# A change to a kernel

A Trainium2 kernel in raw Bass. Each change is traced through the code before it is run; then its result is given, and at the end why.

## The inputs

From the reference program:

~~~python
D_MODEL = 2048
BATCH = 1
SEQ = 256
DEPTH = 1
GRID_W = 64
CTX_LEN = 256
EPS = 1e-6
A_WIDTH = D_MODEL // 2
A_HEAD = 64
A_HEADS = A_WIDTH // A_HEAD
A_DECAY_RANK = 64
A_ICLR_RANK = 64
A_LN_EPS = 64e-5
B_WIDTH = D_MODEL // 2
B_HEADS = 4
B_KEY = B_WIDTH // 2
B_DK = B_KEY // B_HEADS
B_DV = B_WIDTH // B_HEADS
B_GATE_RANK = 16
B_GATE_NORM = 16.0
B_CHUNK = 64
IN_SIZES = (3 * A_WIDTH, A_WIDTH, 2 * A_DECAY_RANK, 2 * A_ICLR_RANK,
            B_KEY, B_KEY, B_WIDTH, B_WIDTH, 2 * B_GATE_RANK, D_MODEL, D_MODEL)
P_IN = 3 * A_WIDTH + A_WIDTH + 2 * A_DECAY_RANK + 2 * A_ICLR_RANK + 2 * B_KEY + 2 * B_WIDTH + 2 * B_GATE_RANK + 2 * D_MODEL
_first_inputs = first_inputs
_narrow_inputs = first_inputs
DEPTH_2 = 2
HEAD_DIM = 128
ROPE_THETA = 10000.0
NORM_EPS = 1e-6
A_HEADS_2 = 8
A_WIDTH_2 = A_HEADS_2 * HEAD_DIM
DIL_CONFIGS = ((128, 1), (512, 4), (2048, 16))
B_VDIM = 2 * HEAD_DIM
B_WIDTH_2 = B_HEADS * B_VDIM
Q_BLOCK = 128
C_HEADS = D_MODEL // HEAD_DIM
def setup_inputs(seed=0):
    out = dict(first_inputs(seed))
    for name, value in second_inputs(seed + 1).items():
        if name != "x":
            out[name + "_2"] = value
    return out
def setup_inputs(seed=0):
    import zlib
    import numpy as np
    out = dict(_drawn_inputs(seed))
    spreads = {}
    factors = {'norm_ab_2': 4.393, 'subln_ab_2': 8.0, 'norm_c_2': 8.0, 'final_norm_2': 2.84}
    for name, (base, spread) in spreads.items():
        noise = np.random.default_rng([zlib.crc32(name.encode()), seed]).standard_normal(out[name].shape)
        drawn = base * np.exp(spread * noise) if base else spread * noise
        out[name] = __import__('jax').numpy.asarray(drawn.astype(out[name].dtype))
    for name, factor in factors.items():
        out[name] = (out[name] * factor).astype(out[name].dtype)
    return out
~~~

## The kernel

This version passes the check below. Parts that the changes do not touch are left out, as marked.

~~~python
import itertools
import math
from contextlib import ExitStack
import concourse.bass as bass
from concourse import mybir
F32 = mybir.dt.float32
F32R = mybir.dt.float32r
ALU = mybir.AluOpType
ACT = mybir.ActivationFunctionType
AX = mybir.AxisListType
P = 128
T = 256
KT = 16
UK = 8
RING = 4
LEAD = 3
DEEP = 8
C = 64
EPS = 1e-6
# ... lines 20 to 24 left out
U_MOD = 64
U_LORA, U_PAIR, U_GLA, U_MERGE, U_OUT, U_HEAD, U_DIFF = 6, 8, 12, 6, 2, 8, 16
# ... lines 27 to 47 left out
CN = {}
# ... lines 49 to 53 left out
NCN = _n
CN2 = {"cos": slice(0, 512), "sin": slice(512, 1024), "dil": slice(1024, 1024 + 384), "caus": slice(1408, 1408 + 384)}
NCN2 = 1408 + 384
def build(nc, stream, xT, par, pair_par, gk_w, consts, consts2, outT):
    ctx = ExitStack()
    with ctx:
        def sb(name, cols, dt=F32, parts=P):
            return ctx.enter_context(nc.sbuf_tensor(name, [parts, cols], dt))
        def sem(name):
            return ctx.enter_context(nc.semaphore(name))
        raw = [sb(f"raw{r}", UK * P).ap().rearrange("p (k n) -> p k n", k=UK) for r in range(RING)]
        whi = [sb(f"whi{r}", UK * P, F32R).ap().rearrange("p (k n) -> p k n", k=UK) for r in range(RING)]
        wlo = [sb(f"wlo{r}", UK * P, F32R).ap().rearrange("p (k n) -> p k n", k=UK) for r in range(RING)]
        acts = sb("acts", 4 * KT * T, F32R).ap().rearrange("p (b s k t) -> p b s k t", b=2, s=2, k=KT)
        ahi, alo = acts[:, 0], acts[:, 1]
        cns = sb("cns", NCN)
        pv = sb("pv", NPV)
        ident = cns[:, CN["ident"]]
        meanw = cns[:, CN["mean"]]
        headw = cns[:, CN["head"]]
# ... lines 74 to 80 stand in the diff
            def __init__(self, handle, base, per, trips):
                self.sem, self.base, self.end = handle, base, base + per * trips
            def wait(self, eng, value):
                eng.wait_ge(self.sem, value + self.base)
        def counts(phase, spec, trips):
            out = {}
            for word in spec.split():
                name, _, per = word.partition(":")
                if free:
                    handle, base = free.pop(0)
# ... lines 91 to 102 left out
        def retire(old):
            free.extend((c.sem, c.end) for c in old.values())
        raw_in = [sem(f"raw_in{r}") for r in range(RING)]
        mod_used = sem("mod_used")
        hi_done = sem("hi_done")
        lo_done = sem("lo_done")
        unit_used = sem("unit_used")
        def load_unit(sp, slot, unit):
            sp.dma_start(raw[slot].rearrange("p k n -> p (k n)"), stream[bass.ds(unit, 1)].rearrange("a p n -> (a p) n")
                         if not isinstance(unit, int) else stream[unit]).then_inc(raw_in[slot], 16)
        def split_hi(act, slot, s):
            if isinstance(s, int):
                rounds = s // RING + 1
            else:
                i, per, k = s
                rounds = i * (per // RING) + k // RING + 1
                s = i * per + k
            act.wait_ge(raw_in[slot], rounds * 16)
            if not isinstance(s, int) or s >= RING:
                act.wait_ge(unit_used, s - (RING - 1))
            nc.scalar.activation(whi[slot], raw[slot], ACT.Copy).then_inc(hi_done, 1)
        def split_lo(pool, slot, s):
            if not isinstance(s, int):
                i, per, k = s
                s = i * per + k
            pool.wait_ge(hi_done, s + 1)
            if not isinstance(s, int) or s >= RING:
                pool.wait_ge(unit_used, s - (RING - 1))
            nc.gpsimd.tensor_tensor(wlo[slot], raw[slot], whi[slot].bitcast(F32), ALU.subtract).then_inc(lo_done, 1)
        def mm_unit(pe, slot, s, out, sel, k0, first, last):
            pe.wait_ge(lo_done, s + 1)
# ... lines 134 to 139 left out
            return ins.then_inc(unit_used, 1)
# ... lines 141 to 147 left out
        def mm_wide(pe, slot, s, bank, hl, k0, first, last, tile_ready=None):
            pe.wait_ge(lo_done, s + 1)
            both_parts = ps[:, bank, :].rearrange("p (b t) -> p b t", b=2)
            ins = None
            for k in range(UK):
                if tile_ready is not None:
                    tile_ready(k0 + k)
                nc.tensor.matmul(both_parts, whi[slot][:, k, :], hl[:, :, k0 + k, :], start=first and k == 0, stop=False)
                ins = nc.tensor.matmul(ps[:, bank, 0:T], wlo[slot][:, k, :], hl[:, 0, k0 + k, :], start=False,
                                       stop=last and k == UK - 1)
            return ins.then_inc(unit_used, 1)
        def mm_wide_tile(pe, base, i, per, k, bank, hl):
            mm_wide(pe, (base + k) % RING, i * per + (base + k), bank, hl, 0, True, False)
            return mm_wide(pe, (base + k + 1) % RING, i * per + (base + k + 1), bank, hl, UK, False, True)
        both = slice(0, 2)
        work_stack = ctx.enter_context(ExitStack())
        LWA = work_stack.enter_context(nc.sbuf_tensor("LWA", [P, 2, 512], F32))
# ... lines 165 to 188 stand in the diff
        s_xn = sem("s_xn")
# ... lines 190 to 309 stand in the diff
                                               rstd[:, T * s:T * s + T], ALU.mult, ALU.mult).then_inc(s_xn, 1)
        def dve_hl(dve, k):
            for s in range(2):
                dve.wait_ge(s_xn, 2 * k + s + 1)
                dve.wait_ge(s_hhi, 2 * k + s + 1)
# ... lines 315 to 422 stand in the diff
            a = place[0]
            place[0] += cols
            assert place[0] <= WORK, place[0]
            return W[:, a:a + cols]
# ... lines 427 to 481 left out
        def sp_pairs(sp):
            for i in range(PAIRS):
                if i < 2:
                    sp.dma_start(params[i], pair_par[i]).then_inc(R["pst_in"].sem, 16)
                for n in range(U_PAIR):
                    s = pair_unit(i, n)
                    sp.wait_ge(lo_done, s - RING + 1)
# ... lines 489 to 509 left out
        def pieces(pe, s, out, sel, k0, per):
            pe.wait_ge(lo_done, s + 1)
            for k in range(UK):
# ... lines 513 to 516 left out
                if k == UK - 1:
                    ins.then_inc(unit_used, 1)
# ... lines 519 to 711 left out
        def pe_scan(pe, i, feed):
# ... lines 713 to 729 left out
            for q in range(8):
# ... lines 731 to 765 left out
                if q < 7:
                    for d, h, tile, b, a, e, cols in both_ways(q):
                        ins = nc.tensor.matmul(ps[side(h), 4 + d, 0:C], BT[side(b), d, tile, side(h)], UU[side(b), side(h)],
                                               start=False, stop=True, skip_group_check=True)
                    ins.then_inc(R["s_mm"].sem, 1)
                    taken_in(q + 1).then_inc(R["taken"].sem, 1)
                if q >= 4:
                    R["rho_mm"].wait(pe, i * 4 + q - 3)
                    apart(pe)
                    for d, h, tile, b, a, e, cols in both_ways(q):
                        nc.tensor.matmul(ps[side(h), 6 + d, cols], VT[side(b), tile, side(h)], BKR5[side(b), h, 1, d, tile],
                                         start=False, stop=False, skip_group_check=True)
                        ins = nc.tensor.matmul(ps[side(h), 6 + d, cols], UU[side(b), side(h)], BKR5[side(b), h, 0, d, tile],
                                               start=False, stop=q == 7, skip_group_check=True)
                    if q == 7:
                        ins.then_inc(R["out_mm"].sem, 1)
                if q == 2 and j < PAIRS:
                    pe_knorm(pe, j)
                fill(fills[q][2])
# ... lines 785 to 794 stand in the diff
                next(first)
            pe_knorm(pe, 0)
            for _ in first:
# ... lines 798 to 805 left out
        def act_hi(act, j, n):
            s = pair_unit(j, n)
            split_hi(act, s % RING, s)
        def act_tanh_w(act, j):
            if j:
                R["xtf"].wait(act, j * 2)
            for d in range(2):
                R["lora_mm"].wait(act, j * 4 + d + 1)
                nc.scalar.activation(turns[j % 2][:, d, :], ps[:, 6 + d, :], ACT.Tanh, bias=hpar[:, d:d + 1],
                                     scale=0.5).then_inc(R["tw_ok"].sem, 1)
        def act_tanh_a(act, j):
            for d in range(2):
                R["lora_mm"].wait(act, j * 4 + 2 + d + 1)
                nc.scalar.activation(TA[:, d, :], ps[:, 6 + d, :], ACT.Tanh, bias=hpar[:, 2 + d:3 + d],
                                     scale=0.5).then_inc(R["ta_ok"].sem, 1)
        def act_pad_k(act, j):
            act.wait_ge(unit_used, pair_unit(j, 2))
            if j:
                R["conv_v"].wait(act, j * 12)
            nc.scalar.activation(padk[:, 1:5, 1:65], image(1), ACT.Copy).then_inc(R["pad_k"].sem, 1)
            nc.scalar.activation(padc[:, 1:257], ps[:, 1, T:], ACT.Copy).then_inc(R["pad_k"].sem, 1)
        def act_pad_r(act, j):
            act.wait_ge(unit_used, pair_unit(j, 4))
            if j:
                R["conv_r"].wait(act, j * 9)
            nc.scalar.activation(padr[:, 1:5, 1:65], image(0), ACT.Copy).then_inc(R["pad_r"].sem, 1)
        def act_pad_v(act, j):
            act.wait_ge(unit_used, pair_unit(j, 6))
            R["conv_k"].wait(act, j * 12 + 12)
            nc.scalar.activation(padk[:, 1:5, 1:65], image(1), ACT.Copy).then_inc(R["pad_v"].sem, 1)
            nc.scalar.activation(padc[:, 1:257], ps[:, 1, T:], ACT.Copy).then_inc(R["pad_v"].sem, 1)
        def act_exp_neg(act, j):
# ... lines 838 to 840 left out
            nc.scalar.activation(KA, CW, ACT.Exp, scale=-1.0).then_inc(R["exps"].sem, 1)
        def act_exp(act, j):
            R["exps"].wait(act, j * 2 + 1)
            nc.scalar.activation(CW, CW, ACT.Exp).then_inc(R["exps"].sem, 1)
        def act_ksq(act, j):
            R["kk"].wait(act, j + 1)
            nc.scalar.activation(halves[j % 2], kkn, ACT.Square).then_inc(R["kksq"].sem, 1)
        def act_ysum(act, i):
            R["out_mm"].wait(act, i + 1)
            nc.scalar.activation(ysum, ps[:, 6, 0:T], ACT.Copy).then_inc(R["ys1"].sem, 1)
        def act_square(act, i):
            R["dev_ok"].wait(act, i + 1)
            nc.scalar.activation(ytmp, ydev, ACT.Square, scale=0.125).then_inc(R["dsq"].sem, 1)
        def act_norm_ln(act, j):
            R["nrm_mm"].wait(act, j + 1)
            nc.scalar.activation(halves[j % 2], ps[:, 0, :], ACT.Ln, bias=kst_[:, 0:1]).then_inc(R["lnn"].sem, 1)
        def act_norm_exp(act, j):
            R["lnn"].wait(act, j + 1)
            nc.scalar.activation(halves[j % 2], halves[j % 2], ACT.Exp, scale=-0.5).then_inc(R["rsn"].sem, 1)
        def act_var_ln(act, i, bank=0):
            R["var_mm"].wait(act, i + 1)
            nc.scalar.activation(yrs, ps[:, bank, T:], ACT.Ln, bias=kst_[:, 1:2]).then_inc(R["lnv"].sem, 1)
        def act_var_exp(act, i):
            R["lnv"].wait(act, i + 1)
            nc.scalar.activation(yrs, yrs, ACT.Exp, scale=-0.5).then_inc(R["rsv"].sem, 1)
        def act_inverse(act, i):
            def turned(lv, d):
                R["t_mm"].wait(act, i * 10 + (lv - 1) * 2 + d + 1)
                nc.scalar.activation(XT[:, d, :], ps[:, 6, :], ACT.Copy).then_inc(R["xt_ev"].sem, 1)
            def token_beta(d):
                R["bt_mm"].wait(act, i * 2 + d + 1)
                nc.scalar.activation(tok1[:, 512 * d:512 * d + 512], ps[:, 7, :], ACT.Copy).then_inc(R["bt_ok"].sem, 1)
            def token_key(d):
                R["kt_mm"].wait(act, i * 2 + d + 1)
                nc.scalar.activation(tok2[:, 512 * d:512 * d + 512], ps[:, 7, :], ACT.Copy).then_inc(R["kt_ok"].sem, 1)
            if i:
                act_ysum(act, i - 1)
            act.wait_ge(unit_used, pair_unit(i, 8))
            R["z_ok"].wait(act, i)
            nc.scalar.activation(zt, ps[:, 0, 0:T], ACT.Copy).then_inc(R["zc"].sem, 1)
# ... lines 881 to 913 left out
            nc.scalar.activation(zs, zt, ACT.Tanh, scale=0.5).then_inc(R["tz"].sem, 1)
            turned(5, 0)
            R["vt_mm"].wait(act, i + 1)
            nc.scalar.activation(VT, ps[:, 7, :].rearrange("p (c f) -> p c f", c=4), ACT.Copy).then_inc(R["vt_ok"].sem, 1)
# ... lines 918 to 1290 left out
        rsg = area(256)
        DEC = area(16).rearrange("p (d c) -> p d c", d=2)
        gkw_all, gkw, gbias = kck, pad0[:, 0:256], pad0[:, 256:260]
        gmask = cns[:, CN["gmask"]].rearrange("p (d t) -> p d t", d=2)
# ... lines 1295 to 1303 stand in the diff
        G = counts("g", names, GH)
        y16 = W[:, 0:KT * T].rearrange("p (k t) -> p k t", k=KT)
        Y_PARTS = (slice(0, 4), slice(4, 8), slice(8, 12), slice(12, 14), slice(14, 16))
# ... lines 1307 to 1310 left out
        def y_high(act, n):
            k = Y_PARTS[n]
            nc.scalar.activation(ahi[:, 1, k, :], y16[:, k, :], ACT.Copy).then_inc(M["yhi"].sem, 1)
        def y_low(dve, n):
            k = Y_PARTS[n]
            M["yhi"].wait(dve, n + 1)
            nc.vector.tensor_tensor(alo[:, 1, k, :], y16[:, k, :], ahi[:, 1, k, :].bitcast(F32), ALU.subtract)\
# ... lines 1318 to 1338 left out
        def pe_gla(pe, feed):
            for i in range(GH):
# ... lines 1341 to 1404 left out
                for q in range(8):
                    if q < 6:
                        addition(q + 1)
                    if q >= 4:
                        G["st_ok"].wait(pe, i * 14 + 2 * q)
                        for d in range(2):
                            c = ORDER[d][q]
                            for m in range(2):
                                o = m * T + C * c
                                ins = nc.tensor.matmul(ps[:, 0, o:o + C], SG[:, q % 2, d, m * P:m * P + P],
                                                       QD[:, d, C * c:C * c + C], start=False, stop=q == 7 and d == 1,
                                                       skip_group_check=True)
# ... lines 1417 to 1421 left out
                G["sq"].wait(pe, i + 1)
# ... lines 1423 to 1425 left out
        def act_gla(act):
            for i in range(GH):
# ... lines 1428 to 1431 left out
                def values(n):
                    act.wait_ge(unit_used, S_GLA + i * U_GLA + (2, 10)[n])
                    if i:
                        G["vt_mm"].wait(act, i)
                    nc.scalar.activation(VF[:, 512 * n:512 * n + 512], ps[:, (1, 3)[n], :], ACT.Copy).then_inc(G["vf_ok"].sem, 1)
# ... lines 1437 to 1449 left out
                nc.scalar.activation(GE, GE, ACT.Exp, scale=-1.0).then_inc(G["gexp"].sem, 1)
                G["gexp"].wait(act, i + 1)
                nc.scalar.activation(GE, GE, ACT.Ln, bias=kst_[:, 2:3]).then_inc(G["gln"].sem, 1)
# ... lines 1453 to 1457 left out
                nc.scalar.activation(QD, GC[:, :, 0:T], ACT.Exp, scale=1.0 / 16).then_inc(G["eq"].sem, 1)
                nc.scalar.activation(KI, GC[:, :, 0:T], ACT.Exp, scale=-1.0 / 16).then_inc(G["ekn"].sem, 1)
                for d in range(2):
                    end = GC[:, d, (C - 1 if d == 0 else 0)::C]
                    nc.scalar.activation(DEC[:, d, :], end, ACT.Exp, scale=1.0 / 16).then_inc(G["dec"].sem, 1)
                G["dif"].wait(act, 2 * i + 2)
                nc.scalar.activation(KS, KS, ACT.Exp, scale=1.0 / 16).then_inc(G["eks"].sem, 1)
# ... lines 1465 to 1476 left out
                act.wait_ge(unit_used, S_GLA + i * U_GLA + 12)
                for n in range(2):
                    nc.scalar.activation(zg[:, T * n:T * n + T], z_held(i, n), ACT.Tanh, scale=0.5).then_inc(G["tz"].sem, 1)
# ... lines 1480 to 1482 left out
                nc.scalar.activation(VTG.rearrange("p c f -> p (c f)"), ps[:, 5:7, :].rearrange("p b n -> p (b n)"),
                                     ACT.Copy).then_inc(G["vt_ok"].sem, 1)
# ... lines 1485 to 1490 left out
                nc.scalar.activation(sqg, ps[:, 0, :], ACT.Square).then_inc(G["sq"].sem, 1)
# ... lines 1492 to 1759 left out
                            .then_inc(N["sq"].sem, 2)
                        ins.then_inc(N["sq"].sem, 1)
                    else:
                        ins.then_inc(N["sq"].sem, 3)
# ... lines 1764 to 1798 left out
                                .then_inc(N["half"].sem, 1)
# ... lines 1800 to 1802 left out
                            nc.vector.tensor_tensor(x, ps[:, bank + n, 0:T], x, ALU.add).then_inc(N["half"].sem, 1)
# ... lines 1804 to 1837 left out
        SC = P ** -0.5
# ... lines 1839 to 1941 left out
        def head_phase(name, base, heads, maskname, y0, out, ready, scale, pe_between, residual):
# ... lines 1943 to 2021 left out
            def dve_(dve):
                def body(i, first=False):
                    if not first:
                        A["done"].wait(dve, i)
                    for b in range(2):
                        half = slice(T * b, T * b + T)
                        A["copy"].wait(dve, 4 * i + b + 1)
                        parts_sum(dve, rot[:, half], b).then_inc(A["part"].sem, 1)
# ... lines 2030 to 2039 left out
                    parts_sum(dve, vf, 2).then_inc(A["part"].sem, 1)
# ... lines 2041 to 2064 left out
                    parts_sum(dve, zz, 7).then_inc(A["part"].sem, 1)
# ... lines 2066 to 2093 left out
        def diff_phase(name, base, heads, y0, scale):
# ... lines 2095 to 2101 left out
            def pe_(pe):
                def unit(i, k, k0):
                    mm_wide(pe, (base + k) % RING, i * U_DIFF + (base + k), 0, acts[:, :, 0], k0, k0 == 0, k0 > 0)
                def body(i, more):
                    def tile(k):
                        mm_wide_tile(pe, base, i, U_DIFF, k, k // 2 % 4, acts[:, :, 0])
                    def wide(k, k0):
# ... lines 2109 to 2145 left out
                    B["sq"].wait(pe, i + 1)
# ... lines 2147 to 2156 left out
            def act_(act):
                with act.Fori(0, heads) as i:
# ... lines 2159 to 2161 left out
                    def turned(n):
                        act.wait_ge(unit_used, i * U_DIFF + (base + 2 * n + 2))
                        B["qk"].wait(act, 4 * i)
                        parts_copy(act, rot2[:, n // 2, n % 2 * T:n % 2 * T + T], n).then_inc(B["copy"].sem, 1)
                        B["part"].wait(act, 8 * i + n + 1)
# ... lines 2167 to 2169 left out
                    def copied(held, n):
                        act.wait_ge(unit_used, i * U_DIFF + (base + 2 * n + 2))
                        parts_copy(act, held[:, n % 2 * T:n % 2 * T + T], n % 4).then_inc(B["copy"].sem, 1)
                    def exps(b):
                        for k in range(2):
                            B["nm"].wait(act, 4 * i + 2 * b + k + 1)
                            n = 2 * b + k
                            nc.scalar.activation(rows(sm2[:, b], k), rows(sm2[:, b], k), ACT.Exp, bias=sx2[:, 4 + n:5 + n],
                                                 scale=SC, accum_out=sx2[:, 8 + n:9 + n]).then_inc(B["p"].sem, 1)
# ... lines 2179 to 2199 left out
                    nc.scalar.activation(pt, ps[:, 6, 0:3 * P], ACT.Copy).then_inc(B["pt_ok"].sem, 1)
# ... lines 2201 to 2203 left out
                    nc.scalar.activation(zt2, zz2, ACT.Tanh, scale=0.5).then_inc(B["tz"].sem, 1)
                    B["o_mm"].wait(act, i + 1)
                    nc.scalar.activation(yv2, ps[:, 4, :], ACT.Square).then_inc(B["sq"].sem, 1)
# ... lines 2207 to 2211 left out
                    nc.scalar.activation(rs2, rs2, ACT.Exp, scale=-0.5).then_inc(B["rs"].sem, 1)
# ... lines 2213 to 2217 left out
            def dve_(dve):
                with dve.Fori(0, heads) as i:
                    B["done"].wait(dve, i)
                    for n in range(4):
                        half = slice(n % 2 * T, n % 2 * T + T)
                        q, r = qk2[:, n // 2, half], rot2[:, n // 2, half]
                        B["copy"].wait(dve, 8 * i + n + 1)
                        parts_sum(dve, r, n).then_inc(B["part"].sem, 1)
                        B["rot"].wait(dve, 8 * i + 2 * n + 2)
                        nc.vector.tensor_tensor(r, ps[:, n, T:], sn[:, half], ALU.mult).then_inc(B["t2"].sem, 1)
                        nc.vector.tensor_tensor(ps[:, n, 0:T], ps[:, n, 0:T], cs[:, half], ALU.mult).then_inc(B["t1"].sem, 1)
# ... lines 2229 to 2253 left out
                    for m in range(2):
                        B["copy"].wait(dve, 8 * i + m + 5)
                        parts_sum(dve, vf2[:, m * T:m * T + T], m).then_inc(B["part"].sem, 1)
                    B["part"].wait(dve, 8 * i + 6)
# ... lines 2258 to 2262 left out
                    for m in range(2):
                        B["copy"].wait(dve, 8 * i + m + 7)
                        parts_sum(dve, zz2[:, m * T:m * T + T], 2 + m).then_inc(B["part"].sem, 1)
                    B["part"].wait(dve, 8 * i + 8)
# ... lines 2267 to 2275 left out
                    for m in range(2):
                        half = slice(m * T, m * T + T)
# ... lines 2278 to 2288 left out
        free.extend((M[word].sem, M[word].base + n) for word, n in
# ... lines 2290 to 2309 left out
            sp.wait_ge(stored, 64)
        block = ctx.enter_context(nc.Block())
        @block.sync
        def _(sp):
# ... lines 2314 to 2320 stand in the diff
            sp_loop(sp, S_OUT1, S_END - S_OUT1)
# ... lines 2322 to 2328 stand in the diff
            pool_merge(pool)
            pool_out1(pool)
            pool_stream(pool, S_DIL, S_OUT2 - S_DIL)
            pool_out2(pool)
# ... lines 2333 to 2368 left out
            dve_after_out2(dve)
            dve_caus(dve)
            dve_out3(dve)
            dve_final(dve)
# ... lines 2373 to 2379 stand in the diff
            pe_dil(pe)
            pe_diff(pe)
            pe_out2(pe)
# ... lines 2383 to 2385 left out
def _shape_constants():
    import numpy as np
    cn = np.zeros((P, NCN), np.float32)
    cn[:, CN["ident"]] = np.eye(P)
# ... lines 2390 to 2393 left out
    cn[:, CN["keep"]] = (tok % C != 0).reshape(1, -1)
# ... lines 2395 to 2414 left out
    half = P // 2
# ... lines 2416 to 2427 left out
def kernel(x, c, ctx, c_ctx, w_mod, b_mod, norm_g, w_in, conv_w, a_w0, a_w2, a_a0, a_a2, a_k_k, a_k_a,
# ... lines 2429 to 2433 left out
    def units(w):
        w = np.asarray(w)
        K, N = w.shape
        return w.reshape(K // 1024, UK, P, N // P, P).transpose(3, 0, 2, 1, 4).reshape(N // P, K // 1024, P, UK * P)
    def paired(w):
        v = units(w)
        return v.reshape(v.shape[0] // 2, 2, 2, P, UK * P).transpose(0, 2, 1, 3, 4).reshape(-1, P, UK * P)
    def woven(*parts):
        parts = [p.reshape(n, -1, P, UK * P) for p, n in parts]
        return np.concatenate(parts, 1).reshape(-1, P, UK * P)
    def feat(v):
        return np.asarray(v).reshape(-1, P).T
    wi = np.asarray(w_in[0])
    lora_g = np.zeros((KT * P, P), np.float32)
    lora_g[:, 0:32] = wi[:, 7424:7456]
# ... lines 2449 to 2455 stand in the diff
        *mods, loras.transpose(1, 0, 2, 3).reshape(-1, P, UK * P),
        woven((units(wi[:, 1024:2048]), 8), (units(wi[:, 0:1024]), 8), (units(wi[:, 2048:3072]), 8),
              (units(wi[:, 3072:4096]), 8)),
        woven((v_b[:, 0], 4), (units(wi[:, 4352:4864]), 4), (z_b[:, 0], 4), (units(wi[:, 4864:5376]), 4), (v_b[:, 1], 4),
# ... lines 2460 to 2469 left out
    xT = np.stack([np.asarray(a)[0].T.reshape(KT, P, T) for a in (x, ctx)]).transpose(2, 0, 1, 3)
    cond = np.stack([np.asarray(c)[0], np.asarray(c_ctx)], 1).reshape(KT, P, 2).transpose(1, 0, 2).reshape(P, 32)
    par = np.concatenate([feat(norm_g[0]), feat(b_mod[0]), feat(final_g), feat(norm_ab_2[0]), feat(norm_c_2[0]),
# ... lines 2473 to 2495 left out
~~~

## The check

Each version is built for the chip and then run in the instruction-level simulator with its race detector on. The run must end, and the outputs must be finite and agree with the reference within bounds. A version can fail by a data race, a semaphore race, a deadlock, NaN or inf, wrong values, a read of memory that it has not written, or a refusal by the build. The simulator fills memory that was never written with NaN and refuses most reads of bytes that still belong to an earlier tile. The race detector takes semaphore waits and drains, with what follows from them, as order. Queue order serves between TensorE's matmuls and transposes, except in the row-tile case below; on another engine it does not order a compute instruction's write after an earlier compute instruction's read, whatever the distance. It also counts as data races, when nothing orders them, two engines on one PSUM bank and 32-partition quadrant, reads included; two matmuls from different row tiles of one tiling mode into one bank and quadrant; and two Pool instructions in which different Q7 cores both read or both write the same 16 partitions, the cores being counted from each operand's start partition. A wait on an engine's compute instruction covers its earlier compute instructions. Most reads of SBUF or PSUM bytes last written under another tensor's name are refused, padding included.

## Change 1, to the kernel above

~~~diff
--- before.py
+++ after.py
@@ -74,7 +74,6 @@
         small = sb("small", 128)
         mod = sb("mod", 96)
         gmul = sb("gmul", 2 * KT)
-        chl = sb("chl", 4 * KT, F32R).ap().rearrange("p (k c) -> p k c", c=4)
         ps = ctx.enter_context(nc.psum_tensor("ps", [P, 8, 512], F32))
         free, fresh = [], []
         class Count:
@@ -165,24 +164,24 @@
         LG = work_stack.enter_context(nc.sbuf_tensor("LG", [32, 512], F32))
         W = work_stack.enter_context(nc.sbuf_tensor("W", [P, WORK], F32))
         xin = W[:, 0:2 * KT * T].rearrange("p (s k t) -> p s k t", s=2, k=KT)
+        row = W[:, 8192:8704].rearrange("p (q n) -> p q n", q=2)
+        wide = W[:, 8704:9216].rearrange("p (k c) -> p k c", c=32)
         rstd = W[:, 9216:9728]
-        sq = W[:, 11776:11776 + 2048].rearrange("p (b s t) -> p b s t", b=4, s=2)
+        sq = W[:, 9728:9728 + 2048].rearrange("p (b s t) -> p b s t", b=4, s=2)
+        part = W[:, 9728:9728 + 512]
         s_par = sem("s_par")
         s_x = sem("s_x")
         s_silu = sem("s_silu")
         s_cond = sem("s_cond")
-        s_chi = sem("s_chi")
-        s_clo = sem("s_clo")
-        s_sel = sem("s_sel")
+        s_cns = sem("s_cns")
         s_sq = sem("s_sq")
         s_sqmm = sem("s_sqmm")
         s_ms = sem("s_ms")
+        s_part = sem("s_part")
+        s_comb = sem("s_comb")
         s_root = sem("s_root")
         s_rstd = sem("s_rstd")
-        mod_hi = sem("mod_hi")
-        mod_lo = sem("mod_lo")
-        s_rowa = sem("s_rowa")
-        s_rowb = sem("s_rowb")
+        s_row = sem("s_row")
         s_turn = sem("s_turn")
         s_mod = sem("s_mod")
         s_gm = sem("s_gm")
@@ -190,120 +189,119 @@
         s_hhi = sem("s_hhi")
         s_hlo = sem("s_hlo")
         scond = small[:, 0:32].rearrange("p (k c) -> p k c", c=2)
-        sel = small[0:4, 72:74]
+        pick = ident.rearrange("p (h b r) -> p h b r", h=2, b=2)[:, :, :, 0:2]
         kst_e = small[:, 107:108]
         mod_v = mod[:, :].rearrange("p (n c) -> p n c", c=2)
         gm_v = gmul[:, :].rearrange("p (n c) -> p n c", c=2)
-        row = W[0:4, 8192:9216]
-        mraw = [W[:, a:a + UK * P] for a in (9728, 10752, 13824, 14848, 15872, 16896, 17920, 18944)]
+        mraw = [W[:, 11776 + UK * P * r:11776 + UK * P * (r + 1)] for r in range(DEEP)]
         mraw_in = [sem(f"mraw_in{r}") for r in range(DEEP)]
-        PLAIN = tuple(range(25, 56, 2))
-        SPLIT = [m for m in range(U_MOD) if m not in PLAIN]
-        QUARTER = (0, 16, 8, 24)
-        QBANK = (2, 4, 2, 0)
+        QT = KT // 4
+        LORA_AFTER = {13: (0, 1, 2), 24: (3,), 30: (4,), 34: (5,)}
+        def sp_mod_unit(sp, m):
+            if m >= DEEP:
+                sp.wait_ge(mod_used, m - DEEP + 1)
+            sp.dma_start(mraw[m % DEEP], stream[m]).then_inc(mraw_in[m % DEEP], 16)
         def sp_start(sp):
             sp.dma_start(pv[:, :], par).then_inc(s_par, 16)
-            sp.dma_start(cns[:, :], consts).then_inc(s_par, 16)
-            for u in range(DEEP):
-                sp.dma_start(mraw[u], stream[u]).then_inc(mraw_in[u], 16)
-                if u == 3:
-                    sp.dma_start(xin, xT).then_inc(s_x, 16)
+            for m in range(4):
+                sp_mod_unit(sp, m)
+            sp.dma_start(cns[:, :], consts).then_inc(s_cns, 16)
+            for m in range(4, DEEP):
+                sp_mod_unit(sp, m)
+            for n in range(2):
+                k = slice(n * KT // 2, (n + 1) * KT // 2)
+                sp.dma_start(xin[:, :, k, :], xT[:, :, k, :]).then_inc(s_x, 16)
         def sp_mod(sp):
-            with sp.Fori(1, U_MOD // DEEP) as i:
-                for r in range(DEEP):
-                    sp.wait_ge(mod_used, i * DEEP + (r - DEEP + 1))
-                    sp.dma_start(mraw[r], stream[bass.ds(i * DEEP + r, 1)].rearrange("a p n -> (a p) n"))\
-                        .then_inc(mraw_in[r], 16)
-        def sp_stream(sp):
-            for s in range(U_LORA):
-                if s >= RING:
-                    sp.wait_ge(lo_done, s - RING + 1)
-                load_unit(sp, s % RING, U_MOD + s)
+            for m in range(DEEP, U_MOD):
+                sp_mod_unit(sp, m)
+                for s in LORA_AFTER.get(m, ()):
+                    if s >= RING:
+                        sp.wait_ge(lo_done, s - RING + 1)
+                    load_unit(sp, s % RING, U_MOD + s)
+            sp.wait_ge(mod_used, U_MOD)
         def sp_loop(sp, base, n):
             with sp.Fori(0, n // RING) as i:
                 for r in range(RING):
                     sp.wait_ge(lo_done, i * RING + (base + r - RING + 1))
                     load_unit(sp, (base + r) % RING, i * RING + (U_MOD + base + r))
         def act_cond(act):
-            act.wait_ge(s_par, 32)
+            act.wait_ge(s_par, 16)
             nc.scalar.activation(small[:, 32:64], pv[:, PV["cond"]], ACT.Tanh, scale=0.5).then_inc(s_silu, 1)
-            act.wait_ge(s_cond, 2)
-            nc.scalar.activation(chl[:, :, 0:2], scond, ACT.Copy).then_inc(s_chi, 1)
         def dve_cond(dve):
+            nc.vector.memset(kst_e, EPS).then_inc(s_ms, 1)
+            nc.vector.memset(wide, 0.0).then_inc(s_ms, 1)
             dve.wait_ge(s_silu, 1)
             nc.vector.scalar_tensor_tensor(small[:, 32:64], small[:, 32:64], 1.0, pv[:, PV["cond"]], ALU.add, ALU.mult)\
                 .then_inc(s_cond, 1)
             dve.wait_ge(s_cond, 1)
+            dve.wait_ge(s_ms, 2)
+            nc.vector.tensor_scalar(wide[:, :, 0:2], small[:, 32:64].rearrange("p (k c) -> p k c", c=2), 0.5, None, ALU.mult)\
+                .then_inc(s_cond, 1)
             nc.vector.tensor_scalar(small[:, 0:32], small[:, 32:64], 0.5, None, ALU.mult).then_inc(s_cond, 1)
-            nc.vector.memset(kst_e, EPS).then_inc(s_ms, 1)
-            nc.vector.tensor_tensor(sel, ident[0:4, 0:2], ident[0:4, 2:4], ALU.add).then_inc(s_sel, 1)
-            dve.wait_ge(s_cond, 2)
-            dve.wait_ge(s_chi, 1)
-            nc.vector.tensor_tensor(chl[:, :, 2:4], scond, chl[:, :, 0:2].bitcast(F32), ALU.subtract).then_inc(s_clo, 1)
         def pe_norm(pe, k):
             pe.wait_ge(s_sq, k + 1)
-            nc.tensor.matmul(ps[:, 7, :], meanw, sq[:, k % 4], start=k == 0, stop=k == KT - 1).then_inc(s_sqmm, 1)
+            j = k % 4
+            nc.tensor.matmul(ps[32 * j:32 * j + 32, 7, :], meanw[:, 0:32], sq[:, j], start=k < 4, stop=k >= KT - 4)\
+                .then_inc(s_sqmm, 1)
+        def pe_combine(pe):
+            pe.wait_ge(s_part, 1)
+            nc.tensor.matmul(ps[:, 5, :], meanw, part, start=True, stop=True).then_inc(s_comb, 1)
         def pe_turn(pe, q):
-            pe.wait_ge(s_rowa, q + 1)
-            pe.wait_ge(s_rowb, q + 1)
-            if q >= 2:
-                pe.wait_ge(s_gm, 1)
-            for j in range(8):
-                n = QUARTER[q] + j
-                ins = nc.tensor.matmul(ps[:, 6, 2 * n:2 * n + 2], row[:, P * j:P * j + P], sel, start=True, stop=True)
+            pe.wait_ge(s_row, q + 1)
+            if q:
+                pe.wait_ge(s_gm, q)
+            out = ps[:, 6, 0:4 * KT].rearrange("p (h g b t c) -> p h g b t c", h=2, g=4, b=2, t=2)
+            for t in range(2):
+                ins = nc.tensor.matmul(out[:, :, q, :, t, :], row[:, q % 2, P * t:P * t + P], pick, start=True, stop=True)
             ins.then_inc(s_turn, 1)
         def pe_mod(pe):
-            pe.wait_ge(s_clo, 1)
-            pe.wait_ge(s_sel, 1)
+            pe.wait_ge(s_cond, 2)
             for m in range(U_MOD):
                 q, k = m // KT, m % KT
-                if m in PLAIN:
-                    pe.wait_ge(mraw_in[m % DEEP], (m // DEEP + 1) * 16)
-                    for b in range(2):
-                        ins = nc.tensor.matmul(ps[0:2, QBANK[q] + b, :], scond[:, k, :], mraw[m % DEEP][:, 512 * b:512 * b + 512],
-                                               start=False, stop=k == KT - 1, skip_group_check=True)
-                else:
-                    n = SPLIT.index(m)
-                    pe.wait_ge(mod_lo, n + 1)
-                    for b in range(2):
-                        nc.tensor.matmul(ps[0:4, QBANK[q] + b, :], chl[:, k, :], whi[n % RING][:, 4 * b:4 * b + 4, :],
-                                         start=k == 0, stop=False, skip_group_check=True)
-                    for b in range(2):
-                        ins = nc.tensor.matmul(ps[0:2, QBANK[q] + b, :], chl[:, k, 0:2], wlo[n % RING][:, 4 * b:4 * b + 4, :],
-                                               start=False, stop=k == KT - 1, skip_group_check=True)
+                if q >= 2 and k == 0:
+                    pe.wait_ge(s_row, q - 1)
+                pe.wait_ge(mraw_in[m % DEEP], (m // DEEP + 1) * 16)
+                for j in range(4):
+                    ins = nc.tensor.matmul(ps[32 * j:32 * j + 32, q % 2, 0:T], wide[:, k, :], mraw[m % DEEP][:, T * j:T * j + T],
+                                           start=k == 0, stop=k == KT - 1)
                 ins.then_inc(mod_used, 1)
-                if 8 <= m < 8 + KT:
-                    pe_norm(pe, m - 8)
-                if q and k == 3:
+                if m == 9:
+                    pe.wait_ge(s_cns, 16)
+                if 9 <= m < 9 + KT // 2:
+                    pe_norm(pe, 2 * (m - 9))
+                    pe_norm(pe, 2 * (m - 9) + 1)
+                if m == 18:
+                    pe_combine(pe)
+                if q and k == 2:
                     pe_turn(pe, q - 1)
+                if q and k in (6, 8, 10, 12):
+                    pe_lora(pe, QT * (q - 1) + (k - 6) // 2)
+            pe_turn(pe, 3)
+            for k in range(3 * QT, KT):
+                pe_lora(pe, k)
         def act_row(act, q):
             act.wait_ge(mod_used, KT * (q + 1))
-            if q:
-                act.wait_ge(s_turn, q)
-            nc.scalar.activation(row[:, 0:512], ps[0:4, QBANK[q], :], ACT.Copy).then_inc(s_rowa, 1)
-        def dve_row(dve, q):
-            dve.wait_ge(mod_used, KT * (q + 1))
-            if q:
-                dve.wait_ge(s_turn, q)
-            nc.vector.tensor_copy(row[:, 512:1024], ps[0:4, QBANK[q] + 1, :]).then_inc(s_rowb, 1)
+            if q >= 2:
+                act.wait_ge(s_turn, q - 1)
+            nc.scalar.activation(row[:, q % 2, :], ps[:, q % 2, 0:T], ACT.Copy).then_inc(s_row, 1)
         def act_hh(act, k):
             for s in range(2):
                 act.wait_ge(s_xn, 2 * k + s + 1)
                 nc.scalar.activation(ahi[:, s, k, :], xin[:, s, k, :], ACT.Identity, bias=mod_v[:, k, s:s + 1])\
                     .then_inc(s_hhi, 1)
-        def dve_half_mod(dve, half):
-            dve.wait_ge(s_turn, 2 * half + 2)
+        def dve_quarter_mod(dve, q):
+            dve.wait_ge(s_turn, q + 1)
             bias = pv[:, PV["b_mod"]].unsqueeze(2).broadcast_to([P, 48, 2])
             rows = ps[:, 6, 0:4 * KT].rearrange("p (n c) -> p n c", c=2)
             g = pv[:, PV["norm_g"]].unsqueeze(2).broadcast_to([P, KT, 2])
-            for part in range(2):
-                n = slice(KT * part + 8 * half, KT * part + 8 * half + 8)
+            for half in range(2):
+                n = slice(KT * half + QT * q, KT * half + QT * q + QT)
                 nc.vector.tensor_tensor(mod_v[:, n, :], rows[:, n, :], bias[:, n, :], ALU.add).then_inc(s_mod, 1)
-            dve.wait_ge(s_mod, 2 * half + 2)
-            n, kk = slice(KT + 8 * half, KT + 8 * half + 8), slice(8 * half, 8 * half + 8)
+            dve.wait_ge(s_mod, 2 * q + 2)
+            n, kk = slice(KT + QT * q, KT + QT * q + QT), slice(QT * q, QT * q + QT)
             nc.vector.scalar_tensor_tensor(gm_v[:, kk, :], mod_v[:, n, :], 1.0, g[:, kk, :], ALU.add, ALU.mult)\
                 .then_inc(s_gm, 1)
-            dve.wait_ge(s_gm, half + 1)
+            dve.wait_ge(s_gm, q + 1)
         def dve_xn(dve, k):
             for s in range(2):
                 nc.vector.scalar_tensor_tensor(xin[:, s, k, :], xin[:, s, k, :], gm_v[:, k, s:s + 1],
@@ -315,108 +313,62 @@
                 nc.vector.scalar_tensor_tensor(alo[:, s, k, :], xin[:, s, k, :], mod_v[:, k, s:s + 1],
                                                ahi[:, s, k, :].bitcast(F32), ALU.add, ALU.subtract).then_inc(s_hlo, 1)
         def act_mod(act):
-            for m in range(U_MOD):
-                if m not in PLAIN:
-                    n = SPLIT.index(m)
-                    act.wait_ge(mraw_in[m % DEEP], (m // DEEP + 1) * 16)
-                    if n >= RING:
-                        act.wait_ge(mod_used, SPLIT[n - RING] + 1)
-                    nc.scalar.activation(whi[n % RING].rearrange("p k n -> p (k n)"), mraw[m % DEEP], ACT.Copy)\
-                        .then_inc(mod_hi, 1)
-                if 6 <= m < 6 + KT:
-                    k = m - 6
-                    if k == 0:
-                        act.wait_ge(s_x, 16)
-                    if k >= 4:
-                        act.wait_ge(s_sqmm, k - 3)
-                    nc.scalar.activation(sq[:, k % 4], xin[:, :, k, :], ACT.Square).then_inc(s_sq, 1)
-                if m == 25:
-                    act.wait_ge(s_sqmm, KT)
-                    act.wait_ge(s_ms, 1)
-                    nc.scalar.activation(rstd, ps[:, 7, :], ACT.Ln, bias=kst_e).then_inc(s_root, 1)
-                    act.wait_ge(s_root, 1)
-                    nc.scalar.activation(rstd, rstd, ACT.Exp, scale=-0.5).then_inc(s_rstd, 1)
-                if m % KT == 0 and m:
-                    act_row(act, m // KT - 1)
-                if m >= 39 and m % 2 == 1 and m < 55:
-                    act_hh(act, (m - 39) // 2)
-            for s in range(3):
-                lora_hi(act, s)
-            act_row(act, 3)
-            lora_hi(act, 3)
-            for k in range(8, KT):
-                act_hh(act, k)
-        def lora_hi(act, s):
-            act.wait_ge(mod_used, U_MOD - RING + s + 1)
-            split_hi(act, s % RING, s)
+            for k in range(KT):
+                if k % (KT // 2) == 0:
+                    act.wait_ge(s_x, 16 * (k // (KT // 2) + 1))
+                if k >= 4:
+                    act.wait_ge(s_sqmm, k - 3)
+                nc.scalar.activation(sq[:, k % 4], xin[:, :, k, :], ACT.Square).then_inc(s_sq, 1)
+            act.wait_ge(s_sqmm, KT)
+            nc.scalar.activation(part, ps[:, 7, :], ACT.Copy).then_inc(s_part, 1)
+            act_row(act, 0)
+            split_hi(act, 0, 0)
+            split_hi(act, 1, 1)
+            act.wait_ge(s_comb, 1)
+            act.wait_ge(s_ms, 1)
+            nc.scalar.activation(rstd, ps[:, 5, :], ACT.Ln, bias=kst_e, scale=KT * P / 32).then_inc(s_root, 1)
+            act.wait_ge(s_root, 1)
+            nc.scalar.activation(rstd, rstd, ACT.Exp, scale=-0.5).then_inc(s_rstd, 1)
+            split_hi(act, 2, 2)
+            for q in range(4):
+                if q:
+                    act_row(act, q)
+                for k in range(QT * q, QT * q + QT):
+                    act_hh(act, k)
+                if q == 1:
+                    for s in range(3, U_LORA):
+                        split_hi(act, s % RING, s)
         def dve_mod(dve):
-            def lora_lo(s):
-                dve.wait_ge(hi_done, s + 1)
-                nc.vector.tensor_tensor(wlo[s], raw[s], whi[s].bitcast(F32), ALU.subtract).then_inc(lo_done, 1)
-            for m in range(U_MOD):
-                if m not in PLAIN:
-                    n = SPLIT.index(m)
-                    dve.wait_ge(mod_hi, n + 1)
-                    if n >= RING:
-                        dve.wait_ge(mod_used, SPLIT[n - RING] + 1)
-                    nc.vector.tensor_tensor(wlo[n % RING].rearrange("p k n -> p (k n)"), mraw[m % DEEP],
-                                            whi[n % RING].rearrange("p k n -> p (k n)").bitcast(F32), ALU.subtract)\
-                        .then_inc(mod_lo, 1)
-                if m % KT == 0 and m:
-                    dve_row(dve, m // KT - 1)
-                if m == 36:
-                    dve_half_mod(dve, 0)
-                    dve.wait_ge(s_rstd, 1)
-                if m >= 38 and m % 2 == 0 and m <= 54:
-                    k = (m - 38) // 2
-                    if k < 8:
+            dve.wait_ge(s_rstd, 1)
+            for q in range(4):
+                dve_quarter_mod(dve, q)
+                for k in range(QT * q, QT * q + QT + 1):
+                    if k < QT * q + QT:
                         dve_xn(dve, k)
-                    if k:
+                    if k > QT * q:
                         dve_hl(dve, k - 1)
-            lora_lo(0)
-            dve_row(dve, 3)
-            lora_lo(1)
-            lora_lo(2)
-            dve_half_mod(dve, 1)
-            for k in range(8, KT + 1):
-                if k < KT:
-                    dve_xn(dve, k)
-                if k > 8:
-                    dve_hl(dve, k - 1)
-        def pool_mod(pool):
-            pool.wait_ge(lo_done, 3)
-            split_lo(pool, 3, 3)
         s_lcp = sem("s_lcp")
-        def pe_lora(pe):
-            def step(kt, t, slot, k):
-                out = ps[:, 2 + t, :]
+        def pe_lora(pe, kt):
+            slots = tuple((3 * (kt // UK) + t) % RING for t in range(3))
+            pe.wait_ge(lo_done, 3 * (kt // UK) + 3)
+            pe.wait_ge(s_hlo, 2 * kt + 2)
+            for t, slot in enumerate(slots):
+                out, k = ps[:, 2 + t, :], kt % UK
                 nc.tensor.matmul(out, whi[slot][:, k, :], ahi[:, :, kt, :], start=kt == 0, stop=False)
                 nc.tensor.matmul(out, whi[slot][:, k, :], alo[:, :, kt, :], start=False, stop=False)
-                return nc.tensor.matmul(out, wlo[slot][:, k, :], ahi[:, :, kt, :], start=False, stop=kt == KT - 1)
-            pe.wait_ge(lo_done, 3)
-            for k in range(UK):
-                pe.wait_ge(s_hlo, 2 * k + 2)
-                for t in range(3):
-                    ins = step(k, t, t, k)
-                    if k == UK - 1:
-                        ins.then_inc(unit_used, 1)
-                if k == 0:
-                    pe_turn(pe, 3)
-            for t in range(3):
-                pe.wait_ge(lo_done, 4 + t)
-                for k in range(UK):
-                    pe.wait_ge(s_hlo, 2 * (UK + k) + 2)
-                    ins = step(UK + k, t, (3 + t) % RING, k)
-                ins.then_inc(unit_used, 1)
+                ins = nc.tensor.matmul(out, wlo[slot][:, k, :], ahi[:, :, kt, :], start=False, stop=kt == KT - 1)
+                if k == UK - 1:
+                    ins.then_inc(unit_used, 1)
         def act_lora(act):
-            for s in range(RING, U_LORA + LEAD):
-                split_hi(act, s % RING, s)
+            split_hi(act, U_LORA % RING, U_LORA)
             act.wait_ge(unit_used, 6)
             nc.scalar.activation(LWA[:, 0, :], ps[:, 2, :], ACT.Tanh).then_inc(s_lcp, 1)
             nc.scalar.activation(LWA[:, 1, :], ps[:, 3, :], ACT.Copy).then_inc(s_lcp, 1)
+            for s in range(U_LORA + 1, U_LORA + LEAD):
+                split_hi(act, s % RING, s)
             nc.scalar.activation(LG[:, :], ps[0:32, 4, :], ACT.Copy).then_inc(s_lcp, 1)
         def pool_lora(pool):
-            for s in range(RING, U_LORA + LEAD):
+            for s in range(U_LORA + LEAD):
                 split_lo(pool, s % RING, s)
         place = [0]
         def area(cols):
@@ -785,10 +737,11 @@
         def pe_pairs(pe):
             first = proj(pe, 0)
             R["hp"].wait(pe, 3)
-            pe.wait_ge(s_lcp, 2)
+            pe.wait_ge(s_lcp, 1)
             pe_lora_out(pe, 0, 0)
             for _ in range(8):
                 next(first)
+            pe.wait_ge(s_lcp, 2)
             R["tw_ok"].wait(pe, 2)
             pe_lora_out(pe, 0, 1)
             for _ in range(30):
@@ -1295,9 +1248,9 @@
         names = ("gw_in=16 gw_ok:2 gk_mm:2 vf_ok:2 gabs:2 gexp:1 gln:1 gl1:2 gl2:1 gc:2 dif:2 eq:1 ekn:1 eks:1 dec:2 "
                  "qd_ok:1 ki_ok:1 ks_ok:1 att_mm:1 at_ok:2 vt_mm:1 vt_ok:1 kst_mm:1 kst_ok:1 ds_mm:7 "
                  "st_ok:14 o_step:3 o_mm:1 tz:2 z_ok:2 sq:1 ms_mm:1 lns:1 rs:1 y1:2 head_done:1 const=6")
-        free.extend(((mod_used, U_MOD), (mod_hi, len(SPLIT)), (mod_lo, len(SPLIT)), (s_sq, KT), (s_sqmm, KT), (s_xn, 2 * KT),
-                     (s_hhi, 2 * KT), (s_hlo, 2 * KT), (s_turn, 4), (s_rowa, 4), (s_rowb, 4), (s_mod, 4), (s_gm, 2), (s_par, 32),
-                     (s_x, 16), (s_silu, 1), (s_cond, 2), (s_chi, 1), (s_clo, 1), (s_sel, 1), (s_ms, 1), (s_root, 1),
+        free.extend(((mod_used, U_MOD), (s_sq, KT), (s_sqmm, KT), (s_xn, 2 * KT),
+                     (s_hhi, 2 * KT), (s_hlo, 2 * KT), (s_turn, 4), (s_row, 4), (s_mod, 8), (s_gm, 4), (s_par, 16), (s_cns, 16),
+                     (s_x, 32), (s_silu, 1), (s_cond, 3), (s_ms, 2), (s_part, 1), (s_comb, 1), (s_root, 1),
                      (s_rstd, 1), (s_lcp, 3)))
         free.extend((handle, U_MOD // DEEP * 16) for handle in mraw_in)
         retire(R)
@@ -2314,7 +2267,6 @@
             sp_start(sp)
             open_counts(sp)
             sp_mod(sp)
-            sp_stream(sp)
             sp_pairs(sp)
             sp_loop(sp, S_GLA, S_MERGE - S_GLA)
             sp_merge(sp)
@@ -2322,7 +2274,6 @@
             sp_store(sp)
         @block.gpsimd
         def _(pool):
-            pool_mod(pool)
             pool_lora(pool)
             pool_pairs(pool)
             pool_gla(pool)
@@ -2373,7 +2324,6 @@
         @block.tensor
         def _(pe):
             pe_mod(pe)
-            pe_lora(pe)
             pe_gla(pe, pe_pairs(pe))
             pe_merge(pe)
             pe_out1(pe)
@@ -2449,7 +2399,7 @@
     ab, cc = np.asarray(w_in_ab_2[0]), np.asarray(w_in_c_2[0])
     v_b, z_b = (units(wi[:, a:a + 1024]).reshape(GH, 2, 2, P, UK * P) for a in (5376, 6400))
     wm = np.asarray(w_mod[0])
-    mods = [wm[:, 1024 * q:1024 * q + 1024].reshape(KT, P, UK * P) for q in (0, 2, 1, 3)]
+    mods = [np.concatenate([wm[:, a + 512 * q:a + 512 * q + 512] for a in (0, 2048)], 1).reshape(KT, P, UK * P) for q in range(4)]
     gates = units(wm[:, 4096:]).reshape(-1, P, UK * P)
     loras = np.concatenate([units(wi[:, 4096:4352]), units(lora_g)])
     stream = np.concatenate([
~~~

### Trace

1. Hunks in order.
 - `chl` (64 F32R columns) goes.
 - W layout: `row` 8192:8704, new `wide` 8704:9216, `rstd` stays, `sq` 9728:11776, `part` over `sq[:,0]`, eight `mraw` from 11776.
 - Semaphores: `s_cns`, `s_part`, `s_comb`, `s_row` in; `s_chi`, `s_clo`, `s_sel`, `mod_hi`, `mod_lo`, `s_rowa`, `s_rowb` out.
 - SP: unrolled mod loads, lora loads woven in, xin split into two DMAs on `s_x`.
 - DVE condition code builds `wide`; PE norm in four column tiles of bank 7, combine in bank 5.
 - PE mod: fp32 column tiles in banks 0/1; turns in bank 6 per quarter; `pe_lora` per kt in banks 2-4.
 - ACT, DVE and Pool loops reordered; `pe_pairs` waits on `s_lcp` 1, then 2.
 - Free list, block calls and the host's `mods` order follow.

2. Layout. `mraw[7]` ends at 11776+8192 = 19968, where the old last slot (18944+1024) ended, so WORK suffices. `part` overwrites `sq[:,0]`: ACT writes it after `act.wait_ge(s_sqmm, KT)`, which covers the PE reads, and those waited on the ACT squares. Closed.

3. Condition. `memset(kst_e)` gives s_ms 1, `memset(wide)` s_ms 2, then `dve.wait_ge(s_ms, 2)` before `wide[:, :, 0:2]`. s_cond reaches 2 with that write, and PE's `wait_ge(s_cond, 2)` covers it. The free list says `(s_cond, 3)` and `(s_ms, 2)`, matching three and two increments. `s_par` is now one DMA; 16 is right for `pv`. `cns` is first used by PE at m == 9 behind `s_cns` 16.

4. Norm. k=0..3 start quadrants 0..3; k=12..15 stop them. `sq` slot k%4 is reused behind `s_sqmm, k-3`. With the 1/2048 weight that the old single-sum form implies, each of the 32 rows in a quadrant holds S_j/2048; combining gives 32·mean/2048, and `scale=KT * P / 32` = 64 restores the mean. All norm tiles contract 128 rows, so there is one row tile, and the quadrants' bits are separate as the Trainium skill's PSUM page states. Correct.

5. Mod matmuls. Stationary `wide[:, k, :]` is 128×32, moving is 256 fp32 columns, output is at partitions 32j. Column tile starts 0/32/64/96 are the legal ones on the TensorE page. All 128 rows of the bank are written, zeros outside rows 32j+{0,1}. Bank reuse: at q=2, k=0, `wait_ge(s_row, 1)` covers ACT's read of bank 0; at q=3, `s_row` 2 covers bank 1.

6. Turn. Out index is 32h+8q+4b+2t+c = 2n+c with n = 16h+4q+2b+t. `pick` selects row 64h+32b+c, that is column chunk j=2h+b. The host puts columns 512q.. in chunks 0,1 and 2048+512q.. in 2,3, so tile n is right. `row` slot reuse waits on `s_turn, q-1`; bank 6 reuse waits on `s_gm, q`, after DVE's `s_mod` wait. Values close.

7. Lora and deadlock. m=18: combine needs `s_part` (ACT after norms at m=16), then turn 0 needs `s_row` 1 (mod_used 16). m=22: kt 0 needs lo_done 3 and s_hlo 2. Units 0-2 are loaded after m=13; ACT splits 0 and 1, takes `s_comb`, makes `rstd`, splits 2, then runs hh 0; DVE quarter 0 needs s_turn 1. No cycle there.
 Middle: ACT splits 4 and 5 after hh 7, waiting unit_used 1 and 2, raised by kt=7 at m=44. kt=7 needs hl 7, already reachable, and m=44 needs only s_row 1. Then row 2 feeds turn 2 at m=50.
 Last: kt 12..15 come after turn 3. Slots for kt≥8 are 3,0,1, units 3,4,5. SP at m=30 waits lo_done 1 and mod_used 23, both before any PE dependency on unit 4. Closed.

8. Tail. SP's new `wait_ge(mod_used, U_MOD)` covers PE reads of `mraw`, and of `sq`/`part` through earlier PE instructions. `split_hi(2, 6)` needs unit_used 3 and the pair load, which waits lo_done 3. `proj` appears to use banks 0/1 from the pad copies; bank 1's last mod reader is covered by turn 3's `s_row` 4. Which half of LWA `pe_lora_out(pe, 0, 0)` reads is left out.

9. xin, the remaining hunk. SP issues, with nothing between them:
 `for n in range(2): ... sp.dma_start(xin[:, :, k, :], xT[:, :, k, :]).then_inc(s_x, 16)`.
 ACT does `if k % (KT // 2) == 0: act.wait_ge(s_x, 16 * (k // (KT // 2) + 1))`. So at k=0 it waits for 16, at k=8 for 32. Does 16 mean that the first half has landed?
 Both DMAs add to one semaphore and are in flight together: the second waits for no completion of the first. The Trainium skill's DMA page states that each of up to 16 engines posts its own +1, that completion is not FIFO per issuing engine, and that with two in-flight DMAs on one semaphore a wait for the first multiple can pass on the second's increments while the first is unfinished. It asks for one semaphore per in-flight transfer.

10. Does anything else order that first read? ACT's earlier work waits only on `s_par`, and `act_cond` touches no xin. SP's wait before `sp_mod_unit(8)` comes after both xin issues. Squares 0..7 therefore read `xin[:, :, 0:8, :]` behind a wait that either DMA's increments can satisfy. The old code had one xin DMA and a wait for its full 16, so this is new. The 32 at k=8 is sound, being the total. By contrast `mraw_in[r]` has one DMA in flight per semaphore, the next issued only after `mod_used`; `raw_in` likewise through `lo_done`.

11. Weighing. Arithmetic, banks, slot reuse and progress close. The fault met first is the intermediate wait `s_x >= 16` over two unordered DMAs, present on every schedule as an ambiguous wait near the start. A data race on xin is its consequence; the ambiguous wait itself is a semaphore race. The remaining doubt is whether the detector orders two DMAs of one queue; the stated rules give order only to waits and drains. The forecast is a semaphore race on `s_x`.

Verdict before the run: it fails with a semaphore race (chance of passing: 20 in 100).

### Result

The version failed with a semaphore race.

~~~text
SemaphoreRace: Activation (I-1123) waits for semaphore $109 s_x >= 16, which can be met by SP (I-62) (incremented it to 16) and also by SP (I-63) (incremented it to 32): on hardware the wait may pass after either.
~~~

## Trying a fix

Step 9 found it: I-62 and I-63 are the two `xin` loads, and Activation's I-1123 waits for `s_x` >= 16, which either can meet. The repair must give each half its own semaphore; waiting for 32 at once would lose the early start.

~~~diff
--- before.py
+++ after.py
@@ -172,4 +172,5 @@
         s_par = sem("s_par")
         s_x = sem("s_x")
+        s_x2 = sem("s_x2")
         s_silu = sem("s_silu")
         s_cond = sem("s_cond")
@@ -211,5 +212,5 @@
             for n in range(2):
                 k = slice(n * KT // 2, (n + 1) * KT // 2)
-                sp.dma_start(xin[:, :, k, :], xT[:, :, k, :]).then_inc(s_x, 16)
+                sp.dma_start(xin[:, :, k, :], xT[:, :, k, :]).then_inc((s_x, s_x2)[n], 16)
         def sp_mod(sp):
             for m in range(DEEP, U_MOD):
@@ -316,5 +317,5 @@
             for k in range(KT):
                 if k % (KT // 2) == 0:
-                    act.wait_ge(s_x, 16 * (k // (KT // 2) + 1))
+                    act.wait_ge((s_x, s_x2)[k // (KT // 2)], 16)
                 if k >= 4:
                     act.wait_ge(s_sqmm, k - 3)
@@ -1251,5 +1252,5 @@
         free.extend(((mod_used, U_MOD), (s_sq, KT), (s_sqmm, KT), (s_xn, 2 * KT),
                      (s_hhi, 2 * KT), (s_hlo, 2 * KT), (s_turn, 4), (s_row, 4), (s_mod, 8), (s_gm, 4), (s_par, 16), (s_cns, 16),
-                     (s_x, 32), (s_silu, 1), (s_cond, 3), (s_ms, 2), (s_part, 1), (s_comb, 1), (s_root, 1),
+                     (s_x, 16), (s_x2, 16), (s_silu, 1), (s_cond, 3), (s_ms, 2), (s_part, 1), (s_comb, 1), (s_root, 1),
                      (s_rstd, 1), (s_lcp, 3)))
         free.extend((handle, U_MOD // DEEP * 16) for handle in mraw_in)
~~~

Each semaphore now receives one DMA's 16, so the waits at k = 0 and k = 8 name one transfer each. The free list records 16 for both, which keeps later bases right. The extra entry shifts which handles later counts take, and the change removed seven semaphores against four added, so room should remain. The main risk is a second fault in the reordered code, some of it left out, that the early stop hid. Chance of passing: 73 in 100.

The patched version passed the check.

The run confirms that one semaphore for each half clears the message and that nothing else stops the patched version, which was not run on a chip. The patch cures the fault and gives up none of the change. The cause's "must give each half its own semaphore" is too strong: `sp.wait_ge(s_x, 16)` between the two loads would also serve, but would hold SP back. In the other loads that the change touches (`s_par`, `s_cns`, `mraw_in`, `raw_in`), each semaphore has one DMA in flight at a time.

## Why change 1 failed

The deciding rule is on the Trainium skill's DMA page: a completion semaphore counts up to 16 engines that finish independently, so with two DMAs in flight on it a wait for part of the total can pass early. Before the change one DMA loaded `xin` and the wait was for its full 16. A chip could be harmed too: the squares of k = 0 to 7 may read `xin` before it has landed, and the page records stale data measured on trn2 from this pattern.

The trace in hindsight. The forecast was right. Steps 9 and 10 decided it. Step 7 says "m=44 needs only s_row 1", which is wrong. The bank wait at m=32 is for `s_row` 1, but PE reaches m=44 only past `pe_turn(pe, 1)` at m=34, which waits for `s_row` 2 and `s_gm` 1. ACT gives `s_row` 2 in `act_row(act, 1)`, before hh 4 and before splits 4 and 5, so no cycle follows and the step's conclusion stands. Step 8 rested on left-out lines for `proj` and `pe_lora_out`; the patched version keeps those lines, so its pass settles that doubt in the simulator. Step 11's doubt about queue order is settled by the message.

To carry over. When one DMA is split into several on one semaphore and a wait is placed on the partial count, check whether a later DMA can be in flight at that wait; if so, give each its own semaphore, wait only for the full total, or hold the later DMA back until the earlier one has completed.
